# A change to a kernel

A Trainium2 kernel in Tile. Each change is traced through the code before it is run; then its result is given, and at the end why.

## The inputs

From the reference program:

~~~python
D_MODEL = 1024
BATCH = 1
SEQ = 1024
DEPTH = 1
DEC_BATCH = 1
DEC_SEQ = 64
PAST_LEN = 256
CHUNK = 64
SB_HEADS = 16
SB_HEAD_DIM = 64
SB_WIDTH = SB_HEADS * SB_HEAD_DIM
CONV_CH = D_MODEL
CONV_WIDTH = 31
MEM_TOKENS = 256
MEM_HEADS = 4
MEM_HEAD_DIM = D_MODEL // MEM_HEADS
MEM_WIDTH = MEM_HEADS * MEM_HEAD_DIM
N_BRANCH = 3
FFN_DIM = 2816
FFN_CONV_WIDTH = 3
Q_BLOCK = 128
NORM_EPS = 1e-6
IN_WIDTH = 3 * SB_WIDTH + 2 * CONV_CH + MEM_WIDTH + N_BRANCH * D_MODEL
kernel_name = 'stickbreak_conformer_memory_streaming_encoder'
_drawn_inputs = setup_inputs
def setup_inputs(seed: int = 0) -> dict:
    key = jax.random.key(seed)
    ks = iter(jax.random.split(key, 40))
    def nrm(shape, scale=1.0):
        return jax.random.normal(next(ks), shape, jnp.float32) * scale
    def gain(shape):
        return 1.0 + nrm(shape, 0.02)
    L = DEPTH
    return {
        'x_prompt': nrm((BATCH, SEQ, D_MODEL)),
        'x_sample': nrm((DEC_BATCH, DEC_SEQ, D_MODEL)),
        'mem_prompt': nrm((BATCH, MEM_TOKENS, D_MODEL)),
        'cache_sb_k': nrm((L, DEC_BATCH, SB_HEADS, PAST_LEN, SB_HEAD_DIM)),
        'cache_sb_v': nrm((L, DEC_BATCH, SB_HEADS, PAST_LEN, SB_HEAD_DIM)),
        'state_conv': nrm((L, DEC_BATCH, CONV_WIDTH - 1, CONV_CH), 0.5),
        'state_ffn_conv': nrm((L, DEC_BATCH, FFN_CONV_WIDTH - 1, 2 * FFN_DIM)),
        'cache_mem_k': nrm((L, DEC_BATCH, MEM_HEADS, MEM_TOKENS, MEM_HEAD_DIM)),
        'cache_mem_v': nrm((L, DEC_BATCH, MEM_HEADS, MEM_TOKENS, MEM_HEAD_DIM)),
        'g_mem': gain((L, D_MODEL)),
        'w_mem_kv': nrm((L, D_MODEL, 2 * MEM_WIDTH), D_MODEL ** -0.5),
        'g_mix_pre': gain((L, D_MODEL)),
        'g_mix_post': gain((L, D_MODEL)),
        'w_in': nrm((L, D_MODEL, IN_WIDTH), D_MODEL ** -0.5),
        'w_sb_o': nrm((L, SB_WIDTH, D_MODEL), SB_WIDTH ** -0.5),
        'conv_dw_w': nrm((L, CONV_WIDTH, CONV_CH), CONV_WIDTH ** -0.5),
        'conv_dw_b': nrm((L, CONV_CH), 0.02),
        'conv_ln_g': gain((L, CONV_CH)),
        'conv_ln_b': nrm((L, CONV_CH), 0.02),
        'w_conv_o': nrm((L, CONV_CH, D_MODEL), CONV_CH ** -0.5),
        'w_mem_o': nrm((L, MEM_WIDTH, D_MODEL), MEM_WIDTH ** -0.5),
        'w_out': nrm((L, D_MODEL, D_MODEL), D_MODEL ** -0.5),
        'g_ffn_pre': gain((L, D_MODEL)),
        'g_ffn_post': gain((L, D_MODEL)),
        'w_ffn_up': nrm((L, D_MODEL, 2 * FFN_DIM), D_MODEL ** -0.5),
        'ffn_dw_w': nrm((L, FFN_CONV_WIDTH, 2 * FFN_DIM), FFN_CONV_WIDTH ** -0.5),
        'w_ffn_down': nrm((L, FFN_DIM, D_MODEL), FFN_DIM ** -0.5),
    }
def setup_inputs(seed=0):
    import zlib
    import numpy as np
    out = dict(_drawn_inputs(seed))
    spreads = {}
    factors = {'g_mem': 8.071,
     'g_mix_post': 3.441,
     'conv_ln_g': 4.233,
     'conv_ln_b': 5.188,
     'g_ffn_pre': 2.871,
     'g_ffn_post': 17.99,
     'cache_sb_k': 3.071}
    for name, (base, spread) in spreads.items():
        noise = np.random.default_rng([zlib.crc32(name.encode()), seed]).standard_normal(out[name].shape)
        drawn = base * np.exp(spread * noise) if base else spread * noise
        out[name] = __import__('jax').numpy.asarray(drawn.astype(out[name].dtype))
    for name, factor in factors.items():
        out[name] = (out[name] * factor).astype(out[name].dtype)
    return out
~~~

## The kernel

This version passes the check below. Parts that the changes do not touch are left out, as marked.

~~~python
from contextlib import ExitStack
import concourse.bass as bass
import concourse.tile as tile
from concourse import mybir
from concourse.masks import make_identity, make_upper_triangular
from concourse._compat import with_exitstack
F32 = mybir.dt.float32
F32R = mybir.dt.float32r
BF16 = mybir.dt.bfloat16
AF = mybir.ActivationFunctionType
ALU = mybir.AluOpType
AX = mybir.AxisListType
PSUM = bass.MemoryType.PSUM
DRAM = bass.MemoryType.DRAM
P = 128
D = 1024
NK = D // P
TP = 1024
TS = 64
T = TP + TS
# ... lines 21 to 27 left out
NO = TP + 2 + TS
HW = 4 * 274
CH = ((0, 364), (364, 362), (726, 362))
# ... lines 31 to 44 left out
def encoder_step(ctx: ExitStack, tc: tile.TileContext, I, O):
    nc = tc.nc
    ACT, DVE, POOL, PE, SP = nc.scalar, nc.vector, nc.gpsimd, nc.tensor, nc.sync
    cp = ctx.enter_context(tc.tile_pool(name="cp", bufs=1))
    held = ctx.enter_context(ExitStack())
    wp = held.enter_context(tc.tile_pool(name="wp", bufs=2, reuse_waits="tile"))
    hp = held.enter_context(tc.tile_pool(name="hp", bufs=NK, reuse_waits="tile"))
    banks = ctx.enter_context(ExitStack())
    pp = banks.enter_context(tc.tile_pool(name="pp", bufs=2, space=PSUM))
    dp = ctx.enter_context(tc.tile_pool(name="dp", bufs=1, space=DRAM))
    def bank(tag, name):
        return pp.tile([P, 512], F32, tag=tag, name=name, bufs={"mm": 3, "av": 1}.get(tag, 2))
# ... lines 57 to 64 left out
    mean = cp.tile([P, P], F32, name="mean")
    POOL.memset(mean, 1.0 / D)
# ... lines 67 to 81 left out
    def split(hi, lo, src):
        ACT.copy(out=hi, in_=src)
        DVE.tensor_tensor(out=lo, in0=src, in1=hi.bitcast(F32), op=ALU.subtract)
    def split_scaled(hi, lo, src, col):
        ACT.activation(hi, src, AF.Copy, scale=col)
        DVE.scalar_tensor_tensor(
            out=lo, in0=src, scalar=col, in1=hi.bitcast(F32), op0=ALU.mult, op1=ALU.subtract
# ... lines 89 to 91 left out
    units = [(nm, i) for i in range(NK) for nm in ("cb", "ca", "qm", "ga", "gb")] + [("gc", i) for i in range(NK)]
    base = {"cb": CB, "ca": CA, "qm": CM, "ga": GA, "gb": GB, "gc": GC}
# ... lines 94 to 104 left out
            r = wp.tile([P, NK, P], F32, tag="wraw", name=f"wraw{i}", bufs=3)
# ... lines 106 to 114 left out
            hi = wp.tile([P, NK, P], F32R, tag="whi", name=f"whi{i}")
# ... lines 116 to 118 left out
    def next_w(ahead=2):
# ... lines 120 to 127 left out
        raws.pop(i, None)
        return ready.pop(i)
# ... lines 130 to 135 left out
    def dense_steps(r, chunks, evac, name, kouter=False, ahead=2, tags=("mm",) * 3, lag=0):
        w = next_w(ahead)
        if kouter:
            ps = [bank(tags[i], f"{name}_{i}") for i in range(len(chunks))]
            order = [(k + lag * (ci == 2), ci, k) for k in range(NK) for ci in range(len(chunks))]
            for _, ci, k in sorted(order):
                t0, n = chunks[ci]
                mms(ps[ci][:, :n], w, r, k, (slice(None), slice(t0, t0 + n)), k == 0, k == NK - 1)
                if k == NK - 1:
                    evac(ps[ci][:, :n], t0, n)
                yield k == NK - 1
            return
        for ci, (t0, n) in enumerate(chunks):
            ps = bank(tags[ci], f"{name}_{ci}")
            for k in range(NK):
                mms(ps[:, :n], w, r, k, (slice(None), slice(t0, t0 + n)), k == 0, k == NK - 1)
                if k == NK - 1:
                    evac(ps[:, :n], t0, n)
                yield k == NK - 1
    def dense(*args, **kw):
        for end in dense_steps(*args, **kw):
            if end:
                yield
    def run(g):
        for _ in g:
            pass
    def act_rows(name):
        hi = [hp.tile([P, HW], F32R, tag="ah", name=f"{name}h{k}")[:, :T] for k in range(NK)]
        lo = [hp.tile([P, HW], F32R, tag="al", name=f"{name}l{k}")[:, :T] for k in range(NK)]
        return hi, lo
    def rstd_of(ms, n, pool, name, tag="rstd", bufs=4):
        r = pool.tile([P, 1], F32, tag=tag, name=name, bufs=bufs)
        POOL.tensor_scalar(out=r[:n], in0=ms[:n], scalar1=EPS, scalar2=None, op0=ALU.add)
        POOL.tensor_tensor(out=r[:n], in0=r[:n], in1=mhalf[:n], op=ALU.pow)
        return r
    def segs(t0, n, gap):
        out = []
        if t0 < TP:
            m = min(n, TP - t0)
            out.append((0, m, t0))
        if t0 + n > TP:
            s = max(t0, TP)
            out.append((s - t0, t0 + n - s, s + gap))
        return out
    def layer_norm(t, tile_of):
# ... lines 181 to 190 stand in the diff
        PE.matmul(mu[:, :n], mean, s[:, :n], start=True, stop=True)
# ... lines 192 to 198 stand in the diff
        PE.matmul(var[:n, 0:1], s[:, :n], mean[:, 0:1], start=True, stop=True)
# ... lines 200 to 206 stand in the diff
        yield
        rs = bank("z", f"lrs{t}")
        PE.matmul(rs[:, :n], mean[:n, :], dg[:n, :n], start=True, stop=True)
# ... lines 210 to 217 stand in the diff
    with ExitStack() as st:
        ep = st.enter_context(tc.tile_pool(name="ep", bufs=1, reuse_waits="tile"))
        cw = ep.tile([P, 248], F32, name="cw")
        cst = ep.tile([P, NK * 30], F32, name="cst")
        grow = ep.tile([NK, P], F32, tag="cs", name="grow", bufs=2)
        SP.dma_start(out=grow, in_=I["g_mem"][0].rearrange("(r c) -> r c", c=P))
        def token_tile(src, n, name, tag):
            xt = ep.tile([P, D], F32, tag=tag, name=name, bufs={"qm": 4, "sg": 1}.get(tag, 2))
            SP.dma_start(out=xt[:n], in_=src)
            return xt
        def rstd_raw(xt, n, name, tag="rstd", bufs=4):
            junk = ep.tile([P, D], BF16, tag="junk", name=f"junk_{name}", bufs=1)
            ms = ep.tile([P, 1], F32, tag="ms", name=f"ms_{name}", bufs=4)
            ACT.activation(junk[:n], xt[:n], AF.Square, scale=1.0 / 32.0, accum_out=ms[:n])
            return rstd_of(ms, n, ep, f"rstd_{name}", tag, bufs)
        def norm(xt, n, name):
            r = rstd_raw(xt, n, name)
            DVE.tensor_scalar_mul(xt[:n], xt[:n], r[:n, 0:1])
        def turn(tiles, hi, lo, t0, gcol, name):
            n = sum(m for _, m in tiles)
            def piece(k):
                ps = bank("z" if k % 2 else "tr", f"{name}_{k}")
                o = 0
                for xt, m in tiles:
                    PE.transpose(ps[:, o : o + m], xt[:m, k * P : (k + 1) * P], ident[:m, :m])
                    o += m
                split_scaled(hi(k)[:, t0 : t0 + n], lo(k)[:, t0 : t0 + n], ps[:, :n], gcol[:, k : k + 1])
            return [lambda k=k: piece(k) for k in range(NK)]
        def x_tile(t):
            src = I["x_prompt"][0][t * P : (t + 1) * P, :] if t < 8 else I["x_sample"][0]
            return token_tile(src, rows_of(t), f"x{t}", XTAG[t])
        def vec_in(rows, n, c):
            ps = bank("tr", f"vecT{c}")
            PE.transpose(ps[:, :n], rows, ident[:n, :n])
            (DVE.tensor_copy if c == 0 else ACT.copy)(out=vec[:, c : c + n], in_=ps[:, :n])
        XTAG = ("qm",) * 4 + ("gt", "gt", "u", "u", "sg")
        hT = act_rows("h")
# ... lines 255 to 262 left out
        def vec_rows():
            rows = ep.tile([40, P], F32, tag="cs", name="vrows", bufs=2)
# ... lines 265 to 267 left out
        def x_group(ts):
            return [lambda t=t: norm(xts[t], rows_of(t), f"x{t}") for t in ts] + turn(
                [(xts[t], rows_of(t)) for t in ts], lambda k: hT[0][k], lambda k: hT[1][k], ts[0] * P, g_pre_c, f"xT{ts[0]}"
            )
        def small_inputs():
            r31 = ep.tile([124, 2, P], F32, tag="kf", name="r31", bufs=2)
            SP.dma_start(out=r31, in_=I["conv_dw_w"][0].rearrange("t (k c) -> (t k) c", c=P).rearrange("(a r) c -> r a c", r=124))
            r3 = ep.tile([66, 2, P], F32, tag="kf", name="r3", bufs=2)
            SP.dma_start(out=r3, in_=I["ffn_dw_w"][0].rearrange("t (k c) -> (t k) c", c=P).rearrange("(a r) c -> r a c", r=66))
            rst = ep.tile([30, D], F32, tag="acc", name="rst", bufs=2)
            SP.dma_start(out=rst, in_=I["state_conv"][0, 0])
            rfs = ep.tile([88, P], F32, tag="cs", name="rfs", bufs=2)
# ... lines 280 to 300 left out
        with tc.manual_schedule(engines={mybir.EngineType.Activation}):
# ... lines 302 to 306 left out
        def mem_kv(kv):
            acc = [bank(tag, f"mkv{kv}_{i}") for i, tag in enumerate(("mm", "mm", "mm", "av"))]
            for k in range(NK):
                wh, wl = (w.rearrange("p k c -> p (k c)") for w in next_w())
                for i, ps in enumerate(acc):
# ... lines 312 to 316 left out
                if k < NK - 1:
                    yield
            stage = []
            for a in range(2):
                st = ep.tile([P, D], F32, tag="ost", name=f"mst{kv}{a}", bufs=2)
                ACT.activation(st[:, 0:512], acc[2 * a], AF.Copy, scale=rmem[a][:, 0:1])
                DVE.tensor_scalar_mul(st[:, 512:D], acc[2 * a + 1], rmem[a][:, 0:1])
# ... lines 324 to 329 left out
            yield
# ... lines 331 to 344 left out
        bg = []
        owed = [0.0]
        def drain(n):
            owed[0] += n
            while owed[0] >= 1 and bg:
                bg.pop(0)()
                owed[0] -= 1
            owed[0] = min(owed[0], 1.0)
        def conv_ops(i, u):
            acc = ep.tile([P, 1118], F32, tag="acc", name=f"acc{i}", bufs=2)
            def first():
                ACT.activation(acc, u[:, 0:1118], AF.Identity, bias=cb_c[:, i : i + 1], scale=cw[:, i : i + 1])
            def tap(t):
                DVE.scalar_tensor_tensor(
                    out=acc, in0=u[:, t : t + 1118], scalar=cw[:, t * 8 + i : t * 8 + i + 1], in1=acc,
                    op0=ALU.mult, op1=ALU.add,
                )
            def last():
                SP.dma_start(out=d_cc[i * P : (i + 1) * P, 0:TP], in_=acc[:, 0:TP])
                SP.dma_start(out=d_cc[i * P : (i + 1) * P, TP:T], in_=acc[:, 1054:1118])
            return [first] + [lambda t=t: tap(t) for t in range(1, 31)] + [last]
        def conv_state(i, u):
            tp = bank("tr", f"cs{i}")
            PE.transpose(tp[:30, 0:P], u[:, 1024:1054], ident)
            PE.transpose(tp[:30, P : 2 * P], u[:, 1118:1148], ident)
            cs = ep.tile([30, 2 * P], F32, tag="cs", name=f"cso{i}", bufs=2)
            ACT.copy(out=cs, in_=tp[:30, : 2 * P])
            SP.dma_start(out=O["conv_state_prompt"][0, 0][:, i * P : (i + 1) * P], in_=cs[:, 0:P])
            SP.dma_start(out=O["conv_state_sample"][0, 0][:, i * P : (i + 1) * P], in_=cs[:, P : 2 * P])
        def mem_attention(h, qh, ql):
            ost = [ep.tile([P, T], F32, tag="ost", name=f"ost{h}{j}", bufs=2) for j in range(2)]
            kr = ep.tile([P, 2, 256], F32, tag="mst", name=f"ckr{h}", bufs=2)
# ... lines 377 to 379 left out
            ckh = ep.tile([P, 2, 256], F32R, tag="ck", name=f"ckh{h}", bufs=2)
            ckl = ep.tile([P, 2, 256], F32R, tag="ck", name=f"ckl{h}", bufs=2)
# ... lines 382 to 386 left out
            yield
# ... lines 388 to 394 left out
            def softmax(sc, n, m, pt, name):
                mx = ep.tile([P, 2], F32, tag="mx", name=f"mx{name}", bufs=4)
                sm = ep.tile([P, 2], F32, tag="sm", name=f"sm{name}", bufs=4)
                DVE.tensor_reduce(
                    out=mx[:n, :m], in_=sc[:n, : 256 * m].rearrange("p (a b) -> p a b", b=256), op=ALU.max, axis=AX.X
                )
                DVE.tensor_scalar_mul(mx[:n, :m], mx[:n, :m], -1.0 / 16.0)
                for a in range(m):
                    ACT.activation(
                        pt[:n, a, :], sc[:n, a * 256 : (a + 1) * 256], AF.Exp, bias=mx[:n, a : a + 1],
                        scale=1.0 / 16.0, accum_out=sm[:n, a : a + 1],
                    )
                DVE.reciprocal(sm[:n, :m], sm[:n, :m])
                for a in range(m):
                    DVE.tensor_scalar_mul(pt[:n, a, :], pt[:n, a, :], sm[:n, a : a + 1])
            for g in range(2):
                pt = ep.tile([P, 4, 256], F32, tag="b", name=f"mp{h}{g}", bufs=4)
                for b in range(2):
                    sc = bank("z", f"msc{h}{g}{b}")
                    for a in range(2):
                        scores(sc[:, a * 256 : (a + 1) * 256], 4 * g + 2 * b + a, mkh[h], mkl[h])
                    softmax(sc, P, 2, pt[:, 2 * b : 2 * b + 2, :], f"{h}{g}{b}")
                    yield
                yield
                ph = ep.tile([P, 2, 512], F32R, tag="b", name=f"mph{h}{g}", bufs=4)
                pl = ep.tile([P, 2, 512], F32R, tag="b", name=f"mpl{h}{g}", bufs=4)
                for a in range(2):
                    tp = bank("tr", f"mpT{h}{g}{a}")
                    for t in range(4):
                        PE.transpose(tp[:, t * P : (t + 1) * P], pt[:, t, a * P : (a + 1) * P], ident)
                    split(ph[:, a, :], pl[:, a, :], tp)
                yield
                for j in range(2):
                    o = bank("z", f"mo{h}{g}{j}")
                    c = slice(h * 256 + j * P, h * 256 + (j + 1) * P)
                    for a in range(2):
                        PE.matmul(o, mvh[a][:, c], ph[:, a, :], start=a == 0, stop=False)
                        PE.matmul(o, mvh[a][:, c], pl[:, a, :], start=False, stop=False)
                        PE.matmul(o, mvl[a][:, c], ph[:, a, :], start=False, stop=a == 1)
                    ACT.copy(out=ost[j][:, g * 512 : (g + 1) * 512], in_=o)
                yield
            sc = bank("z", f"msc{h}s")
# ... lines 437 to 447 stand in the diff
                    PE.matmul(
                        o[:, j * TS : (j + 1) * TS], vr[:, a, j * P : (j + 1) * P], pf[:, a * TS : (a + 1) * TS],
                        start=a == 0, stop=a == 1,
                    )
            for j in range(2):
                ACT.copy(out=ost[j][:, TP:T], in_=o[:, j * TS : (j + 1) * TS])
                SP.dma_start(out=d_om[(2 * h + j) * P : (2 * h + j + 1) * P, :], in_=ost[j])
            yield
        mem_gens = []
        def step_mem(n=1):
            for _ in range(n):
                while mem_gens:
                    try:
                        next(mem_gens[0])
# ... lines 462 to 473 stand in the diff
        def conv_b(i):
            sg = ep.tile([P, T], F32, tag="sg", name=f"sg{i}", bufs=1)
            u = ep.tile([P, 1148], F32, tag="u", name=f"u{i}", bufs=2)
            us[i] = (sg, u)
            def evac(ps, t0, n):
                ACT.activation(sg[:, t0 : t0 + n], ps, AF.Sigmoid)
            yield from dense(hT, CH, evac, f"cb{i}")
        def conv_a(i):
            sg, u = us[i]
            def evac(ps, t0, n):
                for o, m, c in segs(t0, n, 60):
                    c0 = c + 30 if c < TP else c
                    DVE.tensor_tensor(
                        out=u[:, c0 : c0 + m], in0=ps[:, o : o + m], in1=sg[:, t0 + o : t0 + o + m], op=ALU.mult
                    )
            yield from dense(hT, CH, evac, f"ca{i}")
        def start_conv(i):
            drain(len(bg))
            _, u = us.pop(i)
            POOL.memset(u[:, 0:30], 0.0)
            POOL.tensor_copy(out=u[:, 1054:1084], in_=cst[:, i * 30 : (i + 1) * 30])
            bg.extend(conv_ops(i, u))
            conv_state(i, u)
        def mem_q(i):
            qmh[i] = ep.tile([P, T], F32R, tag="qm", name=f"qmh{i}", bufs=4)
            qml[i] = ep.tile([P, T], F32R, tag="qm", name=f"qml{i}", bufs=4)
            def evac(ps, t0, n):
                split(qmh[i][:, t0 : t0 + n], qml[i][:, t0 : t0 + n], ps)
            yield from dense(hT, CH, evac, f"qm{i}")
        def pace(g, ops):
            for _ in g:
                drain(ops)
                step_mem()
        todo = [None] * 3
        vrows = []
        slab = 0
        for kv in range(2):
            for _ in mem_kv(kv):
                slab += 1
                if slab == 6:
                    rmem += [rstd_raw(mt[i], P, f"mem{i}", "rmem", 2) for i in range(2)]
                if slab < NT:
                    xts.append(x_tile(slab))
                if slab == 1:
                    vrows.append(vec_rows())
                if slab == 2:
                    vec_in(vrows[0], 40, NK)
                if slab in (4, 8, 9):
                    todo += x_group({4: (0, 1, 2, 3), 8: (4, 5, 6, 7), 9: (8,)}[slab])
                if slab == 8:
                    todo += [lambda h=h: key_turn(h) for h in range(4)]
                if slab == 10:
                    todo.append(small_inputs)
                for _ in range(4):
                    if todo and (f := todo.pop(0)):
                        f()
# ... lines 530 to 540 stand in the diff
            elif nm == "ca":
                pace(conv_a(i), 2.2)
                start_conv(i)
            elif nm == "qm":
                pace(mem_q(i), 2.2)
# ... lines 546 to 565 stand in the diff
            step_mem()
        while live:
            g = live.pop(0)
            if next(g, 0) is None:
# ... lines 570 to 577 stand in the diff
        kept = []
        def project(p, S):
            waiting = []
            def free():
                return p < 2 or all(u.over for u in weave.units[p - 2])
            def keep_q():
                if "qd" not in S:
                    for nm in ("qd", "ql"):
                        S[nm] = [ap.tile([P, T], F32R, tag=nm, name=f"{nm}{p}{i}", bufs=4) for i in range(2)]
                for ps, t0, n in waiting:
                    c = slice(t0, t0 + n)
                    split(S["qd"][0][:, c], S["ql"][0][:, c], ps)
                    weave.work((n, n))
                waiting.clear()
            for end in dense_steps(hT, QCH, lambda *a: waiting.append(a), f"q{p}"):
                if waiting and free():
                    keep_q()
                yield end
            if waiting:
                weave.until(free)
                keep_q()
            for q in (S["qd"], S["ql"]):
                for d, s, e in ((1, 64, 64), (1, 0, 64), (0, 64, 0)):
                    SP.dma_start(out=q[d][s : s + 64, :].bitcast(F32), in_=q[0][e : e + 64, :].bitcast(F32))
            vpast = ap.tile([P, 2, P], F32, tag="vpr", name=f"vpr{p}", bufs=2)
            def load_past(dst, src):
                for i in range(2):
                    SP.dma_start(
                        out=dst[:, :, 64 * i : 64 * i + 64], in_=src[0, 0, 2 * p + i].rearrange("(a p) d -> p a d", p=P)
                    )
            load_past(vpast, I["cache_sb_v"])
            S["vpast"] = vpast
            def token_major(ps, t0, n, nm, out_p, out_s, after=None, guard=None):
                weave.until(lambda: len(kept) < 2)
                kept.append((nm, t0))
                f = ap.tile([P, 384], F32, tag="kvf", name=f"{nm}f{p}_{t0}", bufs=2)
                ACT.copy(out=f[:, :n], in_=ps)
                done = weave.work((n, 0))
                def turn():
                    kept.remove((nm, t0))
                    tp = bank("tr", f"{nm}T{p}_{t0}")
# ... lines 619 to 624 left out
                    sg = ap.tile([P, 384], F32, tag="kvs", name=f"{nm}s{p}_{t0}", bufs=2)
                    ACT.copy(out=sg[:, : m * P], in_=tp[:, : m * P])
                    if after:
                        after(tp, m)
                    for i in range(2):
                        SP.dma_start(
                            out=out_p[0, 0, 2 * p + i, t0 : t0 + m * P].rearrange("(a p) d -> p a d", p=P),
                            in_=sg[:, : m * P].rearrange("p (a c) -> p a c", c=P)[:, :, 64 * i : 64 * i + 64],
                        )
                    if rest:
                        sn = sg[P - rest :, m * P : m * P + P]
                        ACT.copy(out=sn, in_=tp[P - rest :, m * P : m * P + P])
                        if nm == "v":
                            DVE.tensor_copy(out=S["vn"][P - rest :, :], in_=sn)
                        for i in range(2):
                            SP.dma_start(out=out_s[0, 0, 2 * p + i], in_=sn[:, 64 * i : 64 * i + 64])
                weave.late(turn, done, n, after is not None, guard)
# ... lines 642 to 646 left out
            def k_split(dst, ps, c):
                n = c.stop - c.start
                hi = ap.tile([P, 384], F32R, tag="kh", name=f"kh{p}_{n}_{c.start}", bufs=2)
# ... lines 650 to 663 left out
            yield from dense_steps(hT, QCH, evac_k, f"k{p}")
# ... lines 665 to 679 left out
            yield from dense_steps(hT, QCH, evac_v, f"v{p}", kouter=p == NK - 1, lag=3)
        def stick(rows, groups, n, be, r):
            for zt, c0, m in groups:
                ACT.activation(be[:rows, c0 : c0 + m], zt[:rows, :m], AF.Sigmoid, scale=0.125)
                ACT.activation(r[:rows, c0 : c0 + m], zt[:rows, :m], AF.Sigmoid, scale=-0.125)
        def sticks(rows, n, be, r):
            rv = r[:rows, 0:n][:, ::-1]
            DVE.tensor_tensor_scan(out=rv, data0=rv, data1=rv, initial=1.0, op0=ALU.mult, op1=ALU.min)
            DVE.tensor_tensor(out=be[:rows, 0 : n - 1], in0=be[:rows, 0 : n - 1], in1=r[:rows, 1:n], op=ALU.mult)
        def unit(p, S, i, c):
            hr = slice(64 * i, 64 * i + 64)
            qd, ql, ks = S["qd"][i], S["ql"][i], S["ks"][i]
            bes, scores, rest = [], [], []
            def score(tb, gi, k0, m, cell):
                q = slice(tb * P, (tb + 1) * P)
                n = P * (tb + 1)
                if gi == 0:
                    if tb < 4:
                        be = ap.tile([P, 512], F32, tag="bes", name=f"be{p}{i}{tb}", bufs=4)
                        cell.append(ap.tile([P, 512], F32, tag="rs", name=f"r{p}{i}{tb}", bufs=2))
# ... lines 700 to 702 left out
                    bes.append(be)
                z = bank("z", f"z{p}{i}{tb}_{k0}")
                kk = slice(k0, k0 + m)
                PE.matmul(z[:, :m], qd[:, q], ks[:, kk], start=True, stop=False)
                dg = k0 <= tb * P < k0 + m
                PE.matmul(z[:, :m], ql[:, q], ks[:, kk], start=False, stop=not dg)
                if dg:
                    o = tb * P - k0
                    PE.matmul(z[:, o : o + P], identb, maskb, start=False, stop=True)
                be, r = bes[-1], cell[0]
# ... lines 713 to 722 left out
            acc = []
            def turn(b):
# ... lines 725 to 727 left out
                if b < c:
                    for a in range(2):
                        for e in range(2):
                            o = a * 256 + e * P
                            PE.transpose(tp[:, o : o + P], bes[e][:, (2 * b + a) * P : (2 * b + a + 1) * P], ident)
                    split(hi, lo, tp)
                    order = ((2 * b, 0, 0), (2 * b + 1, 0, 256))
                else:
                    PE.transpose(tp[:, 0:P], bes[1][:, (2 * c + 1) * P : (2 * c + 2) * P], ident)
                    for e in range(2):
                        PE.transpose(tp[:, (1 + e) * P : (2 + e) * P], bes[e][:, 2 * c * P : (2 * c + 1) * P], ident)
                    split(hi[:, 0:384], lo[:, 0:384], tp[:, 0:384])
                    order = ((2 * c, 0, P), (2 * c + 1, P, 0))
                split_of[b] = (hi, lo, order)
            def values(b):
                if b == 0:
                    acc.append(bank("av", f"av{p}{i}{c}"))
                av = acc[0]
                hi, lo, order = split_of.pop(b)
                for j, t0, o in order:
# ... lines 748 to 750 left out
                if b == c:
# ... lines 752 to 754 left out
                    os_ = ap.tile([P, 256], F32, tag="os", name=f"os{p}{i}{c}", bufs=2)
                    DVE.tensor_tensor(out=os_[hr, :], in0=av[hr, :256], in1=tmp[hr, :], op=ALU.add)
# ... lines 757 to 759 left out
        def sample_unit(p, S, i):
# ... lines 761 to 764 left out
            def scores():
# ... lines 766 to 771 left out
                be = ap.tile([P, 512], F32, tag="bes", name=f"bes{p}{i}", bufs=4)
                r = ap.tile([P, 512], F32, tag="rs", name=f"rs{p}{i}", bufs=2)
# ... lines 774 to 776 left out
            def turn():
# ... lines 778 to 781 left out
                sf = ap.tile([P, 3 * TS], F32, tag="sf", name=f"sf{p}{i}", bufs=1)
                ACT.copy(
                    out=sf.rearrange("p (a t) -> p a t", a=3),
                    in_=tp[:, : 3 * P].rearrange("p (a t) -> p a t", a=3)[:, :, P - TS :],
                )
                cell.append(sf)
            def values():
                sf = cell[1]
                av = bank("av", f"avs{p}{i}")
                for a in range(2):
                    PE.matmul(av[:, :TS], S["vpast"][:, a, :], sf[:, a * TS : (a + 1) * TS], start=a == 0, stop=False)
                PE.matmul(av[:, :TS], S["vn"], sf[:, 2 * TS :], start=False, stop=True)
                os_ = ap.tile([P, 256], F32, tag="os", name=f"oss{p}{i}", bufs=2)
# ... lines 795 to 801 left out
        class Line:
# ... lines 803 to 816 left out
            def end(self):
                return self.busy[-1][1] if self.busy else 0.0
        class Weave:
# ... lines 820 to 834 left out
            def work(self, sizes, at=None):
                at = (self.now if at is None else at) + self.HOP
# ... lines 837 to 841 left out
            def add(self, units):
# ... lines 843 to 847 left out
            def value(self, force):
# ... lines 849 to 851 left out
                self.vq.pop(0)
# ... lines 853 to 858 left out
            def later(self, force):
# ... lines 860 to 864 left out
                self.lq.pop(0)
# ... lines 866 to 871 left out
            def turn(self, force):
# ... lines 873 to 875 left out
                self.tq.pop(0)
# ... lines 877 to 881 left out
                g, long = u.values.pop(0)
# ... lines 883 to 886 left out
            def score(self, force):
# ... lines 888 to 890 left out
                behind = max(self.act.end, self.dve.end) - self.now > self.BACK
                if not force and (self.zq_ready > self.now or self.z_free[-2] > self.now or self.r_free[-2] > self.now or behind):
                    return 0.0
                self.zq.pop(0)
# ... lines 895 to 903 left out
                    done = self.dve.put(done, self.dve_time(scan))
                    self.r_free.append(done)
                    u.ready = max(u.ready, done + 0.15)
                if last:
                    self.tq += [(u, g, k, i == 0, i == len(u.turns) - 1) for i, (g, k) in enumerate(u.turns)]
                return took
            def take(self, force=False):
                for queue, piece in ((self.vq, self.value), (self.lq, self.later), (self.tq, self.turn), (self.zq, self.score)):
                    if queue and (took := piece(force)):
                        self.now += took
                        return took
                return 0.0
            def left(self):
                return self.zq or self.tq or self.vq or self.lq
            def mix(self, steps):
                for i, _ in enumerate(steps):
                    if i % (3 * NK) == 0:
                        self.work((1024, 1024))
                    self.now += self.STEP
                    while self.left() and self.take():
                        pass
            def until(self, cond):
                n = 0
                while not cond():
                    if not self.take():
                        self.now += 0.1
                        n += 1
                        if n > 60:
                            self.take(force=True)
                            n = 0
            def finish(self):
                self.until(lambda: not self.left())
        weave = Weave()
        def attend(p, S):
            units = []
            for i in range(2):
# ... lines 940 to 946 stand in the diff
            return ap.tile([P, w], F32, tag=tag, name=name, bufs=bufs)[:, : shape[1]]
        def beside_norms(steps):
# ... lines 949 to 960 stand in the diff
                            live.append(g)
                yield
            while live:
                g = live.pop(0)
                if next(g, 0) is None:
                    live.append(g)
        S = {}
        weave.mix(beside_norms(project(0, S)))
        for p in range(NK - 1):
            attend(p, S)
            S = {}
            weave.mix(project(p + 1, S))
        attend(NK - 1, S)
        mem_ops = act_rows("om")
        def mem_row(k):
            raw = ap.tile([P, T], F32, tag="qd", name=f"omr{k}", bufs=4)
            SP.dma_start(out=raw, in_=d_om[k * P : (k + 1) * P, :])
            split(mem_ops[0][k], mem_ops[1][k], raw)
        for k in range(5):
            mem_row(k)
        for _ in range(8):
            if not weave.take():
                weave.now += 0.46
        def silu_row(k):
            raw = ap.tile([P, T], F32, tag="qd", name=f"cvr{k}", bufs=4)
            SP.dma_start(out=raw, in_=d_silu[k * P : (k + 1) * P, :])
            return raw
        def mem_out(m):
            gt = ap.tile([P, T], F32, tag="ks", name=f"mgt{m}", bufs=4)
            SP.dma_start(out=gt, in_=d_gate[2][m * P : (m + 1) * P, :])
            def evac(ps, t0, n):
                DVE.tensor_tensor(out=gt[:, t0 : t0 + n], in0=ps, in1=gt[:, t0 : t0 + n], op=ALU.mult)
            late_rows = list(range(5, NK)) if m == 0 else []
            for i, end in enumerate(dense_steps(mem_ops, CH, evac, f"mo{m}", kouter=m in (0, NK - 1))):
                if late_rows and i % 3 == 0:
                    mem_row(late_rows.pop(0))
                yield end
# ... lines 998 to 1007 left out
    NG = 274
    RW = 2 + 4 * NG
    right = ctx.enter_context(ExitStack())
    op = right.enter_context(tc.tile_pool(name="op", bufs=1, side="right", reuse_waits="tile"))
# ... lines 1012 to 1019 left out
    def project_out(j, ops, name, before, after):
        for m in range(NK):
# ... lines 1022 to 1025 left out
            def evac(ps, t0, n):
                g = gt[:, t0 : t0 + n]
                DVE.tensor_tensor(out=g, in0=ps, in1=g, op=ALU.mult)
                mg = merged[:, m, t0 : t0 + n]
                DVE.tensor_tensor(out=mg, in0=mg, in1=g, op=ALU.add)
            last = name == "sb" and m == NK - 1
            run(dense(
                ops, CH, evac, f"{name}{m}", kouter=m in (0, NK - 1) and not last,
# ... lines 1034 to 1039 left out
    X, ws = [None, None], []
# ... lines 1041 to 1043 left out
    def sub(out, a, b):
        DVE.tensor_tensor(out=out, in0=a, in1=b, op=ALU.subtract)
    y_tiles = tuple(range(NT))
    ow = ctx.enter_context(ExitStack())
    opw = ow.enter_context(tc.tile_pool(name="opw", bufs=1, reuse_waits="tile"))
# ... lines 1049 to 1051 left out
        raw = wp.tile([P, D], F32, tag="wraw", name=f"wor{k}", bufs=3)
# ... lines 1053 to 1064 left out
    def turn_bank(name):
        return bank("tr", name) if ff is None else ff.tile([P, 2, 512], F32, tag="ff", name=name, bufs=4)[:, 0, :]
    def turn_some(dt, gap=0.6, rest=1.2):
        now[0] += dt
        if turns and turns[0][0] <= now[0] and turned[0] + gap <= now[0]:
            turns.pop(0)[1]()
            turned[0] = now[0]
        if others and othered[0] + rest <= now[0]:
            others.pop(0)()
            othered[0] = now[0]
    def residual(t):
        xt = wp.tile([P, D], F32, tag="wraw", name=f"xr{t}", bufs=3)
# ... lines 1077 to 1082 left out
        hi = wp.tile([P, NK, P], F32R, tag="whi", name=f"mgh{t}")
# ... lines 1084 to 1091 left out
    def finish(t, xt, ys):
# ... lines 1093 to 1096 left out
        if t == 8:
            ysum = op.tile([P, T], F32, tag="row", name="ysum", bufs=4)[:, :D]
            for e in range(2):
                c = slice(e * 512, e * 512 + 512)
                ACT.copy(out=ysum[:n, c], in_=ys[e][TS : 2 * TS, :])
                DVE.tensor_tensor(out=ysum[:n, c], in0=ysum[:n, c], in1=ys[e][:n, :], op=ALU.add)
# ... lines 1103 to 1105 left out
        POOL.tensor_tensor(out=ms[:n, 0:1], in0=ms[:n, 0:1], in1=ms[:n, 1:2], op=ALU.add)
        r = rstd_of(ms[:, 0:1], n, op, f"or{t}")
        for e in range(2):
            c = slice(e * 512, e * 512 + 512)
            DVE.scalar_tensor_tensor(out=tt[:n, c], in0=yv[e], scalar=r[:n, 0:1], in1=gpost[:n, c], op0=ALU.mult, op1=ALU.mult)
        DVE.tensor_tensor(out=xt[:n], in0=xt[:n], in1=tt[:n], op=ALU.add)
# ... lines 1112 to 1115 left out
        DVE.tensor_scalar_mul(tt[:n], xt[:n], r2[:n, 0:1])
        return tt, n
    def turn_group(group, wait, then):
        t0 = group[0][0]
        c0 = 2 + (t0 * P if t0 < 8 else TP + 2)
        w = sum(m for _, _, m in group)
        def piece(k):
            ps = turn_bank(f"h2T{t0}_{k}")
            o = 0
            for _, xx, m in group:
# ... lines 1126 to 1133 left out
    def tiles_a():
        X[0] = x_tiles(
# ... lines 1136 to 1138 left out
    def sums(g, j0, j1):
        if g == 0 and X[0] is None:
# ... lines 1141 to 1143 left out
        def form(j, src):
            return lambda: split(*(x[:, :, j0:j1] for x in X[g][j]), src)
# ... lines 1146 to 1166 left out
    def w_tile(pool, tag, name, bufs=None):
# ... lines 1168 to 1172 left out
    for oi, t in enumerate(y_tiles):
# ... lines 1174 to 1178 left out
        elif oi + 1 == NT - 1:
            xts[y_tiles[oi + 1]] = residual(y_tiles[oi + 1])
        elif oi + 2 == NT - 1:
            gate_w.append(wp.tile([P, NK, P], F32, tag="wraw", name="gw0", bufs=3))
            value_w.append(op.tile([P, NK, P], F32, name="vw0"))
            w_load(0)
        ys = [bank("mm" if oi % 2 else "z", f"y{t}_{e}") for e in range(2)]
# ... lines 1186 to 1194 left out
        tt, n = finish(t, xts.pop(t), ys)
        group.append((t, tt, n))
        if t not in (0, 2, 5):
            then = THEN.get(group[0][0])
# ... lines 1199 to 1202 left out
    ff = banks.enter_context(tc.tile_pool(name="ff", bufs=4, space=PSUM, reuse_waits="tile"))
    bp = held.enter_context(tc.tile_pool(name="bp", bufs=1, reuse_waits="tile"))
    wf = [wp.tile([P, NK, P], F32R, tag=("whi", "wlo")[j % 2], name=f"wf{j}") for j in range(4)]
    wf.append(w_tile(op, "row", "wf4", 4).bitcast(F32R))
    wf.append(wp.tile([P, NK, P], F32, tag="wraw", name="wf5", bufs=3).bitcast(F32R))
    wf.append(w_tile(op, "row", "wf6", 4).bitcast(F32R))
    gate_w.append(wp.tile([P, NK, P], F32, tag="wraw", name="gw1", bufs=3))
# ... lines 1210 to 1213 left out
    def w_form(f, j):
# ... lines 1215 to 1219 left out
        if j == 1:
            DVE.tensor_tensor(out=s1, in0=w21, in1=w22, op=ALU.add)
            sub(s2, s1, w11)
        elif j == 2:
            sub(s3, w11, w21)
        elif j == 4:
# ... lines 1226 to 1230 left out
    def product(f, j, gs, steps=None):
        both = ff.tile([P, 2, 512], F32, tag="ff", name=f"ff{f}_{j}{gs[0]}", bufs=4)
        w = wf[j]
        for i, g in enumerate(gs):
            xh, xl = X[g][j]
            ps = both[:, i, :NG]
            for k in range(4):
# ... lines 1238 to 1240 left out
                if steps:
                    steps(0.4)
# ... lines 1243 to 1246 left out
        def add(out, a):
            DVE.tensor_tensor(out=out, in0=a, in1=ps, op=ALU.add)
# ... lines 1249 to 1251 left out
        elif j == P6:
            add(g2, g1)
        elif j == P7:
            add(v1, g2)
        elif j == P5:
            add(g2, g2)
            add(v2, v1)
        elif j == P3:
            add(g2, g2)
        elif j == P2:
            add(g1, g1)
        else:
            add(v1, v1)
    fl = flast.rearrange("p (r f) -> p f r", r=4)
    def conv(f, half):
        raw, m = mf[:, 2 * half + f % 2, :], half * NF + f
        acc = mf[:, 4 + (2 * f + half) % 3, 0:NO]
# ... lines 1269 to 1271 left out
        ACT.activation(acc, raw[:, 0:NO], AF.Copy, scale=fw[:, m : m + 1])
        for t in (1, 2):
            DVE.scalar_tensor_tensor(
                out=acc, in0=raw[:, t : NO + t], scalar=fw[:, t * 44 + m : t * 44 + m + 1], in1=acc,
                op0=ALU.mult, op1=ALU.add,
            )
        return acc
    accs = {}
    def after(f, j):
        if j == 0:
            accs[f] = conv(f, 0)
        elif j == 1:
            ACT.activation(accs[f], accs[f], AF.Gelu_apprx_tanh)
            accs[f, "v"] = conv(f, 1)
        elif j == 3:
            ga, va = accs.pop(f), accs.pop((f, "v"))
            DVE.tensor_tensor(out=ga, in0=ga, in1=va, op=ALU.mult)
# ... lines 1289 to 1292 left out
    X[1] = x_tiles(lambda j, e: bp.tile([P, 4, NG], F32R, name=f"xb{j}{e}"))
    for j in range(7):
        product(0, j, (0,), lambda dt: turn_some(dt, 0.7, 0.4))
    while turns or others:
# ... lines 1297 to 1312 left out
    yp = ctx.enter_context(tc.tile_pool(name="yp", bufs=8, space=PSUM, reuse_waits="tile"))
    gp = ctx.enter_context(tc.tile_pool(name="gp", bufs=1, reuse_waits="tile"))
# ... lines 1315 to 1323 left out
    def g_load(f0, nf, t0, nt):
        hi, lo = (gp.tile([P, GC], F32R, tag=f"g{e}", name=f"g{f0}_{t0}{e}", bufs=2) for e in "hl")
        n = nt * nf
        raw = gp.tile([P, GC], F32, tag="gr", name=f"g{f0}_{t0}r", bufs=2)[:, :n]
# ... lines 1328 to 1338 left out
    def down(y, f, g, i, c, e):
# ... lines 1340 to 1343 left out
        PE.matmul(y, gh[:, i, c], wl[:, HALF[e]], start=False, stop=last and gl is None)
        if gl is not None:
# ... lines 1346 to 1350 left out
    def close_half(t, y, e, o, ms):
        n = rows_of(t)
        c = HALF[e]
        if t == 8:
            ACT.copy(out=o[:n, c], in_=y[TS : 2 * TS, :])
            DVE.tensor_tensor(out=o[:n, c], in0=o[:n, c], in1=y[:n, :], op=ALU.add)
            y = o[:, c]
        ACT.activation(junk[:n], y[:n], AF.Square, scale=1.0 / 32.0, accum_out=ms[:n, e : e + 1])
        DVE.tensor_tensor(out=o[:n, c], in0=y[:n], in1=gpo[:n, c], op=ALU.mult)
    def close(t, o, ms):
        n = rows_of(t)
        r = gp.tile([P, 1], F32, tag="rstd", name=f"fr{t}", bufs=4)
        POOL.tensor_scalar(out=r[:n], in0=ms[:n, 1:2], scalar1=ms[:n, 0:1], scalar2=EPS, op0=ALU.add, op1=ALU.add)
        POOL.tensor_tensor(out=r[:n], in0=r[:n], in1=mhalf[:n], op=ALU.pow)
        dst = O["y_prompt"][0][t * P : (t + 1) * P, :] if t < 8 else O["y_sample"][0]
        x1 = x1s.pop(t)
        for c in HALF if t == 7 else (slice(0, D),):
            DVE.scalar_tensor_tensor(out=o[:n, c], in0=o[:n, c], scalar=r[:n, 0:1], in1=x1[:n, c], op0=ALU.mult, op1=ALU.add)
            SP.dma_start(out=dst[:, c], in_=o[:n, c])
    def y_banks(t):
        return [yp.tile([P, 512], F32, tag="y", name=f"dn{t}_{e}", bufs=8) for e in range(2)]
# ... lines 1372 to 1382 left out
    for f in range(NF):
# ... lines 1384 to 1390 left out
        if f == 5:
# ... lines 1392 to 1399 left out
            late = ctx.enter_context(tc.tile_pool(name="late", bufs=1, reuse_waits="tile"))
            gpo = late.tile([P, D], F32, name="gfpost")
            junk = late.tile([P, 512], BF16, name="junk")
# ... lines 1403 to 1423 left out
    for t in rest:
# ... lines 1425 to 1427 left out
        for f0, nf in CHUNK:
            i += 1
            load_chunk(i)
            g = loaded.pop((t, f0))
# ... lines 1432 to 1457 left out
def kernel(**inputs):
# ... lines 1459 to 1463 left out
    for name in _INS:
        a = np.ascontiguousarray(inputs[name])
        arrays[f"in_{name}"] = a
        ins[name] = nc.dram_tensor(f"in_{name}", a.shape, mybir.dt.from_np(a.dtype), kind="ExternalInput").ap()
    for name, shape in _OUTS:
        outs[name] = nc.dram_tensor(f"out_{name}", shape, F32, kind="ExternalOutput").ap()
# ... lines 1470 to 1472 left out
    return tuple(r.results[0][f"out_{name}"] for name, _ in _OUTS)
~~~

## The check

Each version is built for the chip and then run in the instruction-level simulator with its race detector on. The run must end, and the outputs must be finite and agree with the reference within bounds. A version can fail by a data race, a semaphore race, a deadlock, NaN or inf, wrong values, a read of memory that it has not written, or a refusal by the build. The simulator fills memory that was never written with NaN and refuses most reads of bytes that still belong to an earlier tile. Tile gives a tile its slot at its first write; tiles of one tag take their slots in the order in which the code first writes them, while other ready work may be reordered; a deadlock over slots is found when the kernel is built. The race detector takes semaphore waits and drains, with what follows from them, as order. Queue order serves between TensorE's matmuls and transposes, except in the row-tile case below; on another engine it does not order a compute instruction's write after an earlier compute instruction's read, whatever the distance. It also counts as data races, when nothing orders them, two engines on one PSUM bank and 32-partition quadrant, reads included; two matmuls from different row tiles of one tiling mode into one bank and quadrant; and two Pool instructions in which different Q7 cores both read or both write the same 16 partitions, the cores being counted from each operand's start partition. A wait on an engine's compute instruction covers its earlier compute instructions. Most reads of SBUF or PSUM bytes last written under another tensor's name are refused, padding included.

## Change 1, to the kernel above

~~~diff
--- before.py
+++ after.py
@@ -181,10 +181,11 @@
         n = rows_of(t)
         cols = slice(t * P, t * P + n)
         def big(kind):
-            return tile_of(kind, [P, NK * P], f"l{kind}{t}").rearrange("p (k t) -> p k t", k=NK)[:, :, :n]
+            return tile_of(kind, [P, NK * P], f"l{kind}{t}", t).rearrange("p (k t) -> p k t", k=NK)[:, :, :n]
         ct = big("c")
         SP.dma_start(out=ct, in_=d_cc[:, cols].rearrange("(k p) t -> p k t", p=P))
-        s = tile_of("s", [P, P], f"ls{t}")
+        yield
+        s = tile_of("s", [P, P], f"ls{t}", t)
         DVE.tensor_reduce(out=s[:, :n], in_=ct.rearrange("p k t -> p t k"), op=ALU.add, axis=AX.X)
         yield
         mu = bank("z", f"lmu{t}")
@@ -192,7 +193,7 @@
         DVE.tensor_tensor(out=ct, in0=ct, in1=mu[:, :n].unsqueeze(1).to_broadcast([P, NK, n]), op=ALU.subtract)
         sq = big("q")
         ACT.activation(sq, ct, AF.Square)
-        s = tile_of("v", [P, P], f"lv{t}")
+        s = tile_of("v", [P, P], f"lv{t}", t)
         DVE.tensor_reduce(out=s[:, :n], in_=sq.rearrange("p k t -> p t k"), op=ALU.add, axis=AX.X)
         yield
         var = bank("av", f"lvar{t}")
@@ -200,7 +201,7 @@
         vr = lnr[:n, t : t + 1]
         ACT.activation(vr, var[:n, 0:1], AF.Identity, bias=epsc[:n, 0:1])
         POOL.tensor_tensor(out=vr, in0=vr, in1=mhalf[:n], op=ALU.pow)
-        dg = tile_of("d", [P, P], f"ld{t}")
+        dg = tile_of("d", [P, P], f"ld{t}", t)
         DVE.tensor_scalar(
             out=dg[:n, :n], in0=ident[:n, :n], scalar1=vr, scalar2=float(D), op0=ALU.mult, op1=ALU.mult
         )
@@ -210,8 +211,9 @@
         DVE.tensor_tensor(out=ct, in0=ct, in1=rs[:, :n].unsqueeze(1).to_broadcast([P, NK, n]), op=ALU.mult)
         for k in range(NK):
             ACT.activation(ct[:, k, :], ct[:, k, :], AF.Identity, bias=lb_c[:, k : k + 1], scale=lg_c[:, k : k + 1])
-        ACT.activation(sq, ct, AF.Sigmoid)
-        DVE.tensor_tensor(out=ct, in0=ct, in1=sq, op=ALU.mult)
+        sg = big("q")
+        ACT.activation(sg, ct, AF.Sigmoid)
+        DVE.tensor_tensor(out=ct, in0=ct, in1=sg, op=ALU.mult)
         SP.dma_start(out=d_silu[:, cols].rearrange("(k p) t -> p k t", p=P), in_=ct)
         yield
     norms = list(range(NT))
@@ -437,11 +439,13 @@
             scores(sc[:TS, :256], 8, ckh, ckl)
             pt = ep.tile([TS, 1, 256], F32, tag="pts", name=f"mp{h}s", bufs=1)
             softmax(sc, TS, 1, pt, f"{h}s")
+            yield
             tp = bank("tr", f"mpT{h}s")
             for a in range(2):
                 PE.transpose(tp[:, a * TS : (a + 1) * TS], pt[:, 0, a * P : (a + 1) * P], ident[:TS, :TS])
             pf = ep.tile([P, 2 * TS], F32, tag="cs", name=f"mpf{h}", bufs=2)
             ACT.copy(out=pf, in_=tp[:, : 2 * TS])
+            yield
             o = bank("z", f"mo{h}s")
             for j in range(2):
                 for a in range(2):
@@ -462,12 +466,12 @@
                         break
                     except StopIteration:
                         mem_gens.pop(0)
-        def gate(j, i):
+        def gate(j, i, steps=dense):
             gt = ep.tile([P, T], F32, tag="gt", name=f"gt{j}_{i}", bufs=2)
             def evac(ps, t0, n):
                 ACT.activation(gt[:, t0 : t0 + n], ps, AF.Sigmoid)
-            for _ in dense(hT, CH, evac, f"g{j}_{i}"):
-                yield
+            for end in steps(hT, CH, evac, f"g{j}_{i}"):
+                yield end
             SP.dma_start(out=d_gate[j][i * P : (i + 1) * P, :], in_=gt)
         qmh, qml = {}, {}
         us = {}
@@ -530,11 +534,14 @@
         todo += [lambda a=a: value_split(a) for a in range(2)]
         for f in todo:
             f()
-        def ep_tile(kind, shape, name):
-            tag, bufs = {"c": ("qm", 4), "q": ("u", 2), "s": ("mst", 2), "v": ("ck", 2), "d": ("cs", 2)}[kind]
+        def ep_tile(kind, shape, name, t):
+            tag, bufs = {"q": ("u", 2), "s": ("kf", 2), "v": ("mst", 2), "d": ("cs", 2)}.get(kind) or (
+                (("acc", 2),) * 2 + (("sg", 1),) + (("qm", 4),) * 4 + (("acc", 2),)
+            )[t]
             return ep.tile(shape, F32, tag=tag, name=name, bufs=bufs)
         live = []
         ticks = 0
+        order = ctx.enter_context(ExitStack())
         for nm, i in units:
             if nm == "cb":
                 pace(conv_b(i), 2.2)
@@ -546,20 +553,23 @@
                 if i % 2:
                     mem_gens.append(mem_attention(i // 2, [qmh[i - 1], qmh[i]], [qml[i - 1], qml[i]]))
             elif nm == "gc":
-                for _ in gate(2, i):
-                    step_mem()
+                for end in gate(2, i, dense_steps):
+                    if end:
+                        step_mem()
                     if bg:
-                        drain(3)
-                    elif not mem_gens:
-                        ticks += 2.6
-                        while ticks >= 1:
-                            ticks -= 1
-                            if len(live) < 3 and norms and len(norms) > 1:
-                                live.append(layer_norm(norms.pop(0), ep_tile))
-                            if live:
-                                g = live.pop(0)
-                                if next(g, 0) is None:
-                                    live.append(g)
+                        if end:
+                            drain(3)
+                        if not bg:
+                            order.enter_context(tc.manual_schedule(engines={mybir.EngineType.PE}))
+                        continue
+                    ticks += 1
+                    if ticks % 5 == 0:
+                        if len(live) < 3 and len(norms) > 1:
+                            live.append(layer_norm(norms.pop(0), ep_tile))
+                        if live:
+                            g = live.pop(0)
+                            if next(g, 0) is None:
+                                live.append(g)
             else:
                 pace(gate(("ga", "gb").index(nm), i), 1.8)
         while mem_gens:
@@ -570,8 +580,6 @@
                 live.append(g)
     with ExitStack() as st:
         ap = st.enter_context(tc.tile_pool(name="atp", bufs=1, reuse_waits="tile"))
-        order = ctx.enter_context(ExitStack())
-        order.enter_context(tc.manual_schedule(engines={mybir.EngineType.PE}))
         vn_of = [ap.tile([P, P], F32, name=f"vn{i}") for i in range(2)]
         for i in range(2):
             POOL.memset(vn_of[i][0 : P - TS, :], 0.0)
@@ -940,7 +948,7 @@
                 units += [unit(p, S, i, c) for c in (0, 2, 1, 3)] + [sample_unit(p, S, i)]
             weave.units.append(units)
             weave.add(units)
-        def ap_tile(kind, shape, name):
+        def ap_tile(kind, shape, name, t):
             tag, bufs, w = {
                 "c": ("be7", 1, 1024), "q": ("r1", 1, 1024), "s": ("os", 2, 256), "v": ("os", 2, 256), "d": ("sf", 1, 192)
             }[kind]
@@ -949,12 +957,9 @@
             live, count = [], 0
             for _ in steps:
                 count += 1
-                if count in (1, 2) and norms:
-                    live.append(layer_norm(norms.pop(0), ap_tile))
-                    next(live[-1])
-                if count >= 30 and count % 5 == 0:
-                    if len(live) < 2 and norms:
-                        live.append(layer_norm(norms.pop(0), ap_tile))
+                if count == 1:
+                    live += [layer_norm(t, ap_tile) for t in norms]
+                if count in (1, 10) or count >= 30 and count % 5 == 0:
                     if live:
                         g = live.pop(0)
                         if next(g, 0) is None:
~~~

### Trace

1. The diff, in order.
 - `layer_norm`: passes `t` to `tile_of`, adds a yield after the `ct` load, and takes a new `sg = big("q")` for the sigmoid. The generator now has 5 yields, so 6 `next` calls finish it.
 - `mem_attention`: two more yields in the sample part (banks "z" and "tr", tags "pts" and "cs").
 - `gate`: takes `steps` and yields `end`.
 - `ep_tile`: "c" goes by `t` to acc, acc, sg, qm×4, acc; "s" to kf; "v" to mst.
 - gc loop: walks `dense_steps`, enters `manual_schedule` for PE once `bg` is empty, and runs a norm step every fifth tick without testing `mem_gens`.
 - `atp` block: the PE `manual_schedule` entry is gone from here.
 - `ap_tile`: accepts `t`. `beside_norms`: makes all remaining norms live at count 1 and steps them at counts 1, 10, 30, 35, and so on.

2. New `sg`. Was it written before it is read? `ACT.activation(sg, ct, AF.Sigmoid)` writes the same `[:, :, :n]` view that DVE multiplies. `sq` now ends at its reduction in stage 3, so in tag "u" (2 slots) each of the two tiles lives inside one stage. Three interleaved norms cannot hold it across a yield. Closed.

3. `ep_tile` index. The tuple has 2+1+4+1 = 8 entries, for t 0 to 7. `len(norms) > 1` keeps t = 8 out, so there is no index error. Widths: c needs 1024 columns and acc has 1118; sg and qm tiles have T = 1088; u has 1148. For kf, `r31` is 2×128 columns against 128 needed. These fit.

4. Memory attention. The added yields split softmax, transpose and values. `pt` (pts, 1 slot) is written and read by one generator, and `step_mem` advances only `mem_gens[0]`, so two heads do not interleave. `pf` sits in cs (2 slots) across one yield. A norm's `dg` also uses cs across one yield. Round robin over at most three norms could place two `dg` beside it, which the stage count must answer. In step 6 the first `dg` appears at norm tick 7, about gate step 75, and the second only at tick 12. The first is read at tick 10, so one `dg` and one `pf` overlap at most. Closed.

5. When does `bg` empty? `conv_ops` returns 1+30+1 = 32 closures. After `start_conv(7)`, `qm` drains 3×2.2 and ga and gb drain 3×1.8 each: 17.4 in all, plus a carry of at most 1. So 17 or 18 are popped and 15 or 14 remain. Each gc end drains 3. After 4 ends the total is at most 30.4, below 32; after 5 it is at least 32.4. The fifth end is step 24+16 = 40 of the gc steps. `continue` follows, so ticks start at step 41. `dense_steps` yields 8 per chunk for 3 chunks, 24 per gate, 192 over eight gates. That leaves 152 ticks and 30 norm steps (ticks 5 to 150).

6. How many norms start in 30 steps? At most 3 are live, each needs 6 steps, and new ones append at the tail. By hand, with norm number and stage:
 - 1: 0s1; 2: 0s2 (1 appended); 3: 1s1 (2 appended); 4: 0s3; 5: 2s1; 6: 1s2; 7: 0s4; 8: 2s2; 9: 1s3; 10: 0s5; 11: 2s3; 12: 1s4; 13: norm 0 ends.
 - 14: 3 appended, 2s4; 15: 1s5; 16: 3s1; 17: 2s5; 18: norm 1 ends; 19: 4 appended, 3s2; 20: norm 2 ends; 21: 5 appended, 4s1.
 - 22: 3s3; 23: 5s1; 24: 4s2; 25: 3s4; 26: 5s2; 27: 4s3; 28: 3s5; 29: 5s3; 30: 4s4.
 Norms 3, 4 and 5 are live at the end. The `while live` loop finishes them but pops nothing from `norms`. So `norms` is [6, 7, 8].
 Does this fit the earlier code? There it was 2.6 steps per end at 5 steps per norm. With memory attention finishing some seven ends in, about 17 ends give about 44 steps, enough to start all eight, leaving only norm 8. The counts agree with passing code.

7. Tags s and v in this phase: kf holds at most two s tiles (4 and 5 at steps 24 to 27), and mst holds v across one yield. Norm 3 takes qm at step 16, gate step 120 (end 15), after the third head's last values by the printed yields. Closed on the printed lines.

8. `beside_norms` with three norms. `"c": ("be7", 1, 1024)` gives one slot. `live += [layer_norm(t, ap_tile) for t in norms]`, then round robin:
 - count 1: 6s1, DMA into ct6, which takes be7;
 - count 10: 7s1, DMA into ct7, which needs be7;
 - count 30: 8s1;
 - 35, 40, 45: s2 of 6, 7, 8;
 - 50: 6s3 (mu6); 55: 7s3 (mu7); 60: 8s3; 65: 6s4 (var6).
 ct6 is last read by the DMA to `d_silu` in stage 5, after `PE.matmul(rs...)` of norm 6. Could rs6 run early? PE is in manual schedule, entered in the gc loop on `order`, which belongs to `ctx` and stays open here as before. mu7 therefore precedes var6 and rs6 on PE. mu7 reads s7, reduced from ct7, whose first write waits for ct6's slot. That slot waits for rs6, behind mu7. This is a cycle.

9. Could another order break it? The be7 tag is filled in code order, ct6 then ct7, and TensorE order is fixed. Reordering DVE, ACT or SP removes neither edge. Even two remaining norms would form the same cycle. The "os" tag (2 slots) also takes three s tiles before s6 is read at count 50, a second tight place.

10. Weighing: the new yields, widths and `sg` close. The slot cycle over `be7` follows from 152 ticks giving only 30 norm steps, and it holds on every schedule. It should be found while the kernel is built, before any data is checked. The forecast is a deadlock over slots.

Verdict before the run: it deadlocks (chance of passing: 6 in 100).

### Result

The version deadlocked.

~~~text
DeadlockException: Deadlock detected!
Tile lc7_6349 (needed by I-6350, InstDMACopy from kernel.py::186) is waiting for a slot of tag 'be7' of pool 'atp' (bufs=1); all of that tag's slots are held by lc6_6313.
Tile vpr2_7896 (needed by I-7897, InstDMACopy from kernel.py::613) is waiting for a slot of tag 'vpr' of pool 'atp' (bufs=2); all of that tag's slots are held by vpr0_6404, vpr1_6994.
Tile whi68_6760 (needed by I-6762, InstTensorCopy from kernel.py::83) is waiting for a slot of tag 'whi' of pool 'wp' (bufs=2); all of that tag's slots are held by whi66_6414, whi67_6552.
Tile wraw71_7328 (needed by I-7329, InstDMACopy from kernel.py::110) is waiting for a slot of tag 'wraw' of pool 'wp' (bufs=3); all of that tag's slots are held by wraw68_6556, wraw69_6764, wraw70_7008.
If the tiles on a line above must be live at the same time, raise bufs= for their tag or give some of them another tag.
  line 1475, in kernel: with tile.TileContext(nc) as tc:
~~~

## Trying a fix

Step 8 found this fault: `lc7_6349` waits for tag `be7` of pool `atp` (bufs=1), held by `lc6_6313`, while mu7 stands before rs6 on TensorE. The repair must finish each norm before the next one starts; reinserting its generator at the head of `live` does that.

~~~diff
--- before.py
+++ after.py
@@ -964,10 +964,10 @@
                         g = live.pop(0)
                         if next(g, 0) is None:
-                            live.append(g)
+                            live.insert(0, g)
                 yield
             while live:
                 g = live.pop(0)
                 if next(g, 0) is None:
-                    live.append(g)
+                    live.insert(0, g)
         S = {}
         weave.mix(beside_norms(project(0, S)))
~~~

Norm 6 now ends at count 45, norm 7 runs from count 50, and norm 8 falls in the closing loop. No matmul that frees ct6 stands behind one that needs ct7, and `os`, `sf`, `r1` serve one norm at a time. The open risk is a second fault from the earlier phase that the build error hid; the slots there already scheduled, so a pass is likely. Chance of passing: 88 in 100.

The patched version passed the check.

The run confirms that the slot cycle is gone; nothing was run on a chip. The patch cures the fault and gives up the change's interleaving of norms beside `project(0)`. The cause's "must finish each norm before the next one starts" is too strong: with one `be7` slot, `rs` of norm 6 and the store after it need only not wait behind anything that needs ct7, such as `mu` of norm 7. That the earlier phase's slots "already scheduled" is a reading of tile numbers, which the pass bears out. No other printed place needs mending.

## Why change 1 failed

The deciding rule comes from the code and the slot rule given with the check: a tag's tiles take slots in the order of their first writes, and under `manual_schedule` TensorE keeps the traced order, so the matmul that leads to a tile's release may not stand behind one that needs the next tile of a one-slot tag. Before the change likely only norm 8 was left for this phase, so `be7` served one norm.

On a chip. The build stops while the instructions are being ordered, so no program exists and nothing reaches a chip.

The trace in hindsight. The forecast was right. Step 8 decided it, resting on the counts in steps 5 and 6. Step 4 is false where it says "one `dg` and one `pf` overlap at most": by step 6's own table norm 1's `dg` lives from norm step 12 to 15 and norm 2's from 14 to 17, so two coexist. Whether a `pf` ever joins them the runs do not show. Step 7 is false where it puts the `s` tiles of norms 4 and 5 together from norm step 24: by the same table norm 5's is first written at step 26, so they coexist only from 26 to 27. The count of at most two holds. Step 7's release of qm rested on left-out lines, and step 6's "some seven ends in" was an estimate; the pass shows only that the slots could be filled. The "second tight place" on `os` is not in the message. In the patched version it is gone, since each norm ends before the next one takes its `s`.

To carry over. When interleaved generators share a one-slot tag under a manual TensorE order, count how many are live together and check that no matmul that depends on the later one's tile is traced before the last matmul that the release of the earlier one's tile depends on.
